# Two-layer decoder trunk with SSM, LRU, window attention and gated FFN

A Trainium2 kernel in Tile, and a series of changes to it. Each change is traced through the code, then its result is given.

For each of two layers, `mixers` projects twelve column chunks of the normalised input in two halves, hands each chunk to a generator chain (SSM, LRU, attention and others), and `proj_part` adds the gated output projection to `x`; `ffn` then does the gated feed-forward part. `CH.step()`, `att_tick` and `background()` advance chains, attention units and queued preparation work such as `ada_slabs` between the matmul groups. PSUM is four tiles of two 2 KiB banks each, given out by `Banks.pair()` and `Banks.one()` at build time, while SBUF work tiles come from `Arena`. The framework derives the waits between engines from the order in which reads and writes of each tile are emitted. Matmuls run on the tensor engine, and vector and scalar engines evacuate the banks.

## The inputs

The reference program's inputs, by name, type and shape:

~~~text
x_prompt: float32 [1, 512, 1024]
x_sample: float32 [8, 4, 1024]
cache_k: float32 [2, 8, 128, 2, 64]
cache_v: float32 [2, 8, 128, 2, 64]
state_ssm_re: float32 [2, 8, 16, 64]
state_ssm_im: float32 [2, 8, 16, 64]
state_lru_h: float32 [2, 8, 256]
state_lru_conv: float32 [2, 8, 3, 256]
state_ffn_conv: float32 [2, 8, 2, 5632]
c_prompt: float32 [1, 1024]
c_sample: float32 [8, 1024]
w_ada: float32 [2, 1024, 6144]
b_ada: float32 [2, 6144]
norm1: float32 [2, 1024]
w_in: float32 [2, 1024, 1536]
q_norm: float32 [2, 64]
k_norm: float32 [2, 64]
sinks: float32 [2, 8]
ssm_a_re: float32 [2, 16, 64]
ssm_a_im: float32 [2, 16, 64]
ssm_b_re: float32 [2, 16, 64, 16]
ssm_b_im: float32 [2, 16, 64, 16]
ssm_c_re: float32 [2, 16, 16, 64]
ssm_c_im: float32 [2, 16, 16, 64]
ssm_d: float32 [2, 256]
ssm_log_dt: float32 [2, 16]
ssm_w_glu: float32 [2, 256, 256]
ssm_b_glu: float32 [2, 256]
lru_conv_w: float32 [2, 4, 256]
lru_conv_b: float32 [2, 256]
lru_w_a: float32 [2, 4, 64, 64]
lru_b_a: float32 [2, 256]
lru_w_i: float32 [2, 4, 64, 64]
lru_b_i: float32 [2, 256]
lru_lambda: float32 [2, 256]
out_norm: float32 [2, 1024]
w_o: float32 [2, 1024, 1024]
norm2: float32 [2, 1024]
ffn_w_up: float32 [2, 1024, 5632]
ffn_conv_w: float32 [2, 3, 5632]
ffn_conv_b: float32 [2, 5632]
ffn_w_down: float32 [2, 2816, 1024]
~~~

## The kernel

This version passes the check below. Parts that the changes do not touch are left out, as marked.

~~~python
import math
from contextlib import ExitStack
import numpy as np
import concourse.bass as bass
import concourse.tile as tile
from concourse import mybir
from concourse._compat import with_exitstack
F32 = mybir.dt.float32
F32R = mybir.dt.float32r
I32 = mybir.dt.int32
AF = mybir.ActivationFunctionType
OP = mybir.AluOpType
AX = mybir.AxisListType
PSUM = bass.MemoryType.PSUM
L = 2
NP = 512
NB = 8
NS = 32
NT = NP + NS
KC = 8
FF = 22
PAST = 1024
WIN = 128
EPS = 1e-6
NEG = -1.0e30
HALF = ((0, 256), (256, 544))
PARTS = ((0, 7), (7, 14), (14, 22))
NF = 11
NG = 13
NMID = 16
PRM = {}
# ... lines 32 to 39 left out
NPRM = _n
IN_SHAPES = {
# ... lines 42 to 47 left out
    "ck": (L, 128, 8, 128), "cv": (L, 128, 8, 128),
    "cos": (128, NT), "sin": (128, NT), "maskp": (128, 256), "masks": (128, 160 * 2),
    "eye": (128, 128), "bones": (128, 128),
}
OUT_SHAPES = {
# ... lines 53 to 56 left out
def _constants():
    half = 32
    inv = np.float32(10000.0) ** (-np.arange(half, dtype=np.float32) / np.float32(half))
    pos = np.concatenate([np.arange(NP), np.tile(PAST + np.arange(4), NB)]).astype(np.float32)
# ... lines 61 to 66 left out
    d = q + WIN - s
    k["maskp"] = np.where((d >= 0) & (d < WIN), 0.0, NEG).astype(np.float32)
    rows = np.arange(128)
    t = rows % 4
    bl = rows // 32
    m = np.full((128, 2, 160), NEG, np.float32)
    for B in range(2):
# ... lines 74 to 82 left out
def _feat(a):
    return a.reshape(a.shape[0], -1, 128).transpose(0, 2, 1)
def _head_order():
    r = []
    for c in range(4):
        r += list(range(c * 64, c * 64 + 64)) + list(range((c + 4) * 64, (c + 4) * 64 + 64))
    return np.array(r)
def layout(I):
    I = {n: np.asarray(a) for n, a in I.items()}
    f = np.float32
    A = {}
# ... lines 94 to 99 left out
    ho = _head_order()
    rows = np.concatenate([ho, np.arange(512, 1024)])
    onorm = I["out_norm"][:, rows]
    p = np.zeros((L, 128, NPRM), f)
    def put(n, a):
        p[:, :, PRM[n][0]:PRM[n][1]] = a
# ... lines 106 to 108 left out
    put("qkn", np.stack([np.tile(I["q_norm"], (1, 2)), np.tile(I["k_norm"], (1, 2))], 2))
# ... lines 110 to 115 left out
    put("sinks", np.tile(np.repeat(I["sinks"], 4, 1), (1, 4))[:, :, None])
    def state(a):
        return a.reshape(L, 8, 128).transpose(0, 2, 1)
# ... lines 119 to 132 left out
    A["win"] = w.reshape(L, 8, 128, 12, 128).transpose(0, 3, 2, 1, 4)
    A["wo"] = I["w_o"][:, rows].reshape(L, 8, 128, 8, 128).transpose(0, 3, 2, 1, 4)
    A["wup"] = I["ffn_w_up"].reshape(L, 8, 128, 44, 128).transpose(0, 3, 2, 1, 4)
    A["wdn"] = I["ffn_w_down"].reshape(L, 22, 128, 8, 128).transpose(0, 3, 2, 1, 4)
# ... lines 137 to 158 left out
    A = {n: np.ascontiguousarray(a) for n, a in A.items()}
# ... lines 160 to 162 left out
def unlayout(O):
# ... lines 164 to 166 left out
    pk = O["opk"].transpose(0, 2, 1).reshape(L, 1, 128, 2, 64)
    pv = O["opv"].reshape(L, 1, 128, 2, 64)
    sm = O["ossm"].transpose(2, 0, 4, 3, 1).reshape(2, L, 9, 16, 64)
    lh = O["olh"].transpose(0, 3, 2, 1).reshape(L, 9, 256)
    lc = O["olc"].transpose(0, 3, 4, 2, 1).reshape(L, 9, 3, 256)
    fc = O["offc"].transpose(0, 3, 4, 2, 1).reshape(L, 9, 2, 5632)
    sk = O["osk"].transpose(0, 2, 3, 1).reshape(L, NB, 128, 2, 64)
    sv = O["osv"].reshape(L, NB, 128, 2, 64)
    res = (yp, ys, pk, pv, sm[0][:, :1], sm[1][:, :1], lh[:, :1], lc[:, :1], fc[:, :1],
           sk, sv, sm[0][:, 1:], sm[1][:, 1:], lh[:, 1:], lc[:, 1:], fc[:, 1:])
    return tuple(np.ascontiguousarray(a) for a in res)
class Arena:
    def __init__(self, tiles):
        self.free = list(tiles)
        self.names = {t.tensor.name: t for t in tiles}
    def get(self):
        return self.free.pop(0)
    def put(self, ap):
        t = self.names[ap.tensor.name]
        assert all(t is not f for f in self.free)
        self.free.append(t)
class Banks:
    def __init__(self, tiles):
        self.tiles = tiles
        self.names = {t.tensor.name: i for i, t in enumerate(tiles)}
        self.free = [(i, b) for i in range(len(tiles)) for b in range(2)]
    def pair(self):
        both = [i for i in range(len(self.tiles)) if (i, 0) in self.free and (i, 1) in self.free]
        i = min(both, key=lambda i: max(self.free.index((i, b)) for b in range(2)))
        self.free.remove((i, 0))
        self.free.remove((i, 1))
        return self.tiles[i]
    def one(self, w=512):
        old = self.free[:max(1, len(self.free) - 2)]
        i, b = ([(i, b) for i, b in old if (i, 1 - b) not in self.free] or old)[0]
        self.free.remove((i, b))
        return self.tiles[i][:, b, :w]
    def put(self, ap, pair=False):
        i = self.names[ap.tensor.name]
        for b in (0, 1) if pair else ((ap.offset % 1024) // 512,):
            assert (i, b) not in self.free
            self.free.append((i, b))
@with_exitstack
def trunk(ctx: ExitStack, tc: tile.TileContext, A, O):
    nc = tc.nc
    V, S, T_, G = nc.vector, nc.scalar, nc.tensor, nc.gpsimd
    cp = ctx.enter_context(tc.tile_pool(name="const", bufs=1))
    lp = ctx.enter_context(tc.tile_pool(name="layer", bufs=2))
    wp = ctx.enter_context(tc.tile_pool(name="wts", bufs=4))
    sp = ctx.enter_context(tc.tile_pool(name="small", bufs=3))
    pp = ctx.enter_context(tc.tile_pool(name="psum", bufs=1, space=PSUM))
    def const(name, shape, dt=F32, pool=cp):
        return pool.tile(list(shape), dt, name=name)
    PS = Banks([pp.tile([128, 2, 512], F32, name=f"bank{i}") for i in range(4)])
    pair, one = PS.pair, PS.one
    hs = [(const(f"hh{i}", (128, NT), F32R), const(f"hl{i}", (128, NT), F32R)) for i in range(KC)]
    perm = [const(f"f{i}", (128, 548)) for i in range(NF)]
    AR = Arena(perm)
    def T(w=NT):
        return AR.get()[:, :w]
    def free(*aps):
        for ap in aps:
            AR.put(ap)
    def W(w):
        return sp.tile([128, 288], F32, tag="half", name="half", bufs=4)[:, :w]
    def flat(ps):
        return ps.rearrange("p a b -> p (a b)")[:, 256:800]
    def halves(ps):
        return ps[:, 0, 256:512], ps[:, 1, 0:288]
    def act(out, in_, f, bias=0.0, scale=1.0, **kw):
        return S.activation(out, in_, f, bias=bias, scale=scale, **kw)
    def stt(out, a, s, b, op0, op1, **kw):
        return V.scalar_tensor_tensor(out, a, s, b, op0=op0, op1=op1, **kw)
    def ts(out, a, s1, s2=None, op0=OP.mult, op1=None):
        if s2 is None:
            return V.tensor_scalar(out, a, s1, None, op0=op0)
        return V.tensor_scalar(out, a, s1, s2, op0=op0, op1=op1)
    def f32(ap):
        return ap.bitcast(F32)
# ... lines 246 to 251 left out
    ALPHA = {}
# ... lines 253 to 256 left out
    def neg_rstd(ss, n, out, tmp):
        a, eb = ALPHA[n]
        act(out, ss, AF.Abs_reciprocal_sqrt, bias=eb, scale=a / n)
        act(tmp, out, AF.Square)
        stt(tmp, ss, n * EPS, tmp, OP.add, OP.mult)
        stt(out, tmp, 1.5 * math.sqrt(a), out, OP.subtract, OP.mult)
    def stage(src, kt):
        raw = wp.tile([128, 8, 128], F32, tag="raw", name="raw", bufs=3)[:, :kt]
        nc.sync.dma_start(raw, src)
        hi = wp.tile([128, 8, 128], F32R, tag="whi", name="whi")[:, :kt]
        lo = wp.tile([128, 8, 128], F32R, tag="wlo", name="wlo")[:, :kt]
        S.copy(hi, raw)
        V.tensor_sub(lo, raw, f32(hi))
        return hi, lo
    def mm3(out, w, k, r, sl, first, last):
        a, b = sl
        for i, (wi, ri) in enumerate(((0, 0), (0, 1), (1, 0))):
            T_.matmul(out, w[wi][:, k, :], r[ri][:, a:b], start=first and i == 0, stop=last and i == 2)
    LY = [dict() for _ in range(L)]
    def params(l):
        d = LY[l]
        prm = lp.tile([128, NPRM], F32, name="prm")
        nc.sync.dma_start(prm, A["prm"][l])
        d["prm"] = lambda n: prm[:, PRM[n][0]:PRM[n][1]]
    def ada_slabs(l, banks):
        d = LY[l]
        for bank in banks:
            if bank == 0:
                d["mod"] = lp.tile([128, 48, 9], F32, name="mod")
            ps = None
            for k in range(8):
                for hf in range(2):
                    raw = wp.tile([128, 4, 256], F32, tag="ada", name="ada", bufs=2)
                    nc.sync.dma_start(raw, A["wada"][l, bank, k, hf])
                    if ps is None:
                        ps = one()
                    for g in range(4):
                        T_.matmul(ps[32 * g:32 * g + 32, hf * 256:hf * 256 + 256], silu[:, k, :], raw[:, g, :],
                                  start=(k == 0 and hf == 0), stop=(k == 7), skip_group_check=True)
                    yield
            row = T(512)
            S.copy(row, ps)
            PS.put(ps)
            yield
            pt = one()
            for cb in range(4):
                T_.transpose(pt[:, cb * 128:cb * 128 + 128], row[:, cb * 128:cb * 128 + 128], eye)
            free(row)
            src = pt.rearrange("p (c g r) -> p g c r", c=4, g=4)[:, :, :, 0:9]
            dst = d["mod"][:, bank * 16:bank * 16 + 16, :].rearrange("p (g c) r -> p g c r", g=4)
            b = d["prm"]("bada")[:, bank * 16:bank * 16 + 16].rearrange("p (g c) -> p g c", g=4)
            V.tensor_tensor(dst, src, b[:, :, :, None].to_broadcast([128, 4, 4, 9]), op=OP.add)
            PS.put(pt)
            if bank == 1:
                d["gates"] = True
            if bank == 0:
                d["nal1"] = alpha(l, "norm1", 8)
            if bank == 2:
                d["nal2"] = alpha(l, "norm2", 32)
            yield
    def alpha(l, n, at):
        d = LY[l]
        nn = lp.tile([128, 8], F32, name="neg_" + n)
        ts(nn, d["prm"](n), -1.0)
        o = lp.tile([128, 8, 9], F32, name="al_" + n)
        stt(o, d["mod"][:, at:at + 8, :], 1.0, nn[:, :, None].to_broadcast([128, 8, 9]), OP.add, OP.mult)
        return o
    MAGIC = 12582912.0
    def accurate_exp(out, xin, w):
        t = [sp.tile([128, 8], F32, tag=f"ex{i}", name=f"ex{i}", bufs=1)[:, :w] for i in range(4)]
        xc, k, fr, pl = t
        ts(xc, xin, -87.0, 88.0, OP.max, OP.min)
        ts(k, xc, 1.0 / math.log(2.0), MAGIC, OP.mult, OP.add)
        ts(k, k, MAGIC, None, OP.subtract)
        stt(fr, k, -0.693359375, xc, OP.mult, OP.add)
        stt(fr, k, 2.12194440054690583e-4, fr, OP.mult, OP.add)
        ts(pl, fr, 1.0 / 5040.0)
        for cc in (720.0, 120.0, 24.0, 6.0, 2.0, 1.0):
            stt(pl, pl, 1.0 / cc, fr, OP.add, OP.mult)
        ki = sp.tile([128, 8], I32, tag="exi", name="exi", bufs=1)[:, :w]
        ts(ki, k, 127.0, 8388608.0, OP.add, OP.mult)
        stt(out, pl, 1.0, ki.bitcast(F32), OP.add, OP.mult)
    def cmul(ore, oim, ar, ai, br, bi, t):
        V.tensor_mul(t, ai, bi)
        V.tensor_mul(ore, ar, br)
        V.tensor_sub(ore, ore, t)
        V.tensor_mul(t, ai, br)
        V.tensor_mul(oim, ar, bi)
        V.tensor_add(oim, oim, t)
    def ssm_params(l):
        d = LY[l]
        P = d["prm"]
        c = [0]
        def s8():
            c[0] += 1
            return lp.tile([128, 8], F32, name=f"sp{c[0]}", bufs=1)
# ... lines 353 to 364 left out
        stt(f, nn, -c3, f, OP.mult, OP.add)
        ts(f, f, -3.1415925, 3.1415925, OP.max, OP.min)
        si, co = s8(), s8()
        act(si, f, AF.Sin)
# ... lines 369 to 405 left out
    def bc(ap, w):
        return ap[:, :, None].to_broadcast([128, 4, w])
    def emit_tab(l, h, name, ap):
        d = LY[l]
        if l == 0 and h == 0:
            d[name, h] = ap
            return
        scr = tc.dram_tile([128, 512], F32, name=f"tab_{name}{h}")
        G.dma_start(scr, ap)
        free(ap)
        d[name, h] = scr
    def load_tabs(l, h):
        d = LY[l]
        if l == 0 and h == 0:
            return
        for name in ("br", "bi", "er", "ei", "cr", "ci", "tz"):
            t = T(512)
            nc.sync.dma_start(t, d[name, h])
            d[name, h] = t
    def ssm_tables(l, h):
        d = LY[l]
        pw, kap = d["pw"], d["kap"]
        q = slice(4 * h, 4 * h + 4)
# ... lines 429 to 457 left out
        yield
        pk = one()
        for part, (bb, c0, cc) in enumerate(((Brv, raw[:, 2], Crv), (Biv, C0i, Civ))):
            for jj in range(4):
                rows = slice(32 * jj, 32 * jj + 32)
                T_.matmul(pk[rows, 0:32], bb[:, jj, 3, :], c0[:, jj, :], start=part == 0, stop=part == 1,
                          skip_group_check=True)
            for jj in range(4):
                rows = slice(32 * jj, 32 * jj + 32)
                T_.matmul(pk[rows, 32:128], bb[:, jj, 3, :],
                          cc[:, jj, 0:3].rearrange("p d c -> p (d c)"), start=False, stop=part == 1,
                          skip_group_check=True)
        kk = sp.tile([128, 128], F32, tag="kk", name="kk", bufs=2)
        S.copy(kk, pk[:, :128])
# ... lines 472 to 486 left out
        for n, z in (("br", Br), ("bi", Bi)):
            yield
            ps = one()
            for jj in range(4):
                T_.transpose(ps[:, jj * 128:jj * 128 + 128], z[:, jj * 128:jj * 128 + 128], eye)
            o = T(512)
            S.copy(o, ps)
# ... lines 494 to 496 left out
    def ssm_rot(l):
        d = LY[l]
        E = []
        for h in range(2):
# ... lines 501 to 533 left out
    def lru_params(l):
        d = LY[l]
        P = d["prm"]
        s2 = [lp.tile([128, 2], F32, name=f"lq{i}", bufs=1) for i in range(7)]
# ... lines 538 to 552 left out
        sp2 = lp.tile([128, 2], F32, name="sp2", bufs=1)
        spm4 = lp.tile([128, 2], F32, name="spm4", bufs=1)
# ... lines 555 to 557 left out
        for n in ("lba", "lbi", "glub"):
            o = lp.tile([128, 2], F32, name="h" + n, bufs=1)
            ts(o, P(n), 0.5)
            d["h" + n] = o
        o = lp.tile([128, 8], F32, name="won", bufs=1)
# ... lines 563 to 566 left out
        o = lp.tile([128, 1], F32, name="wk", bufs=1)
        ts(o, P("qkn")[:, 1:2], -1.0)
        d["wk"] = o
        o = lp.tile([128, 4, 2], F32, name="nsink", bufs=1)
        ts(o, P("sink").rearrange("p (g c) -> p c g", g=2), -1.0)
        d["nsink"] = o
        o = lp.tile([128, 1], F32, name="nsinks", bufs=1)
        ts(o, P("sinks"), -1.0)
        d["nsinks"] = o
    SQ = {}
    def sq_accum(c, hf):
        a, b = HALF[hf]
        if c == 0:
            SQ[hf] = sp.tile([128, 288], F32, tag=f"sqacc{hf}", name="sqacc", bufs=1)[:, :b - a]
            act(SQ[hf], x[:, c, a:b], AF.Square)
        else:
            s = W(b - a)
            act(s, x[:, c, a:b], AF.Square)
            V.tensor_add(SQ[hf], SQ[hf], s)
    def norm_half(l, hf, al, sh):
# ... lines 587 to 590 left out
        nr = sp.tile([128, 288], F32, tag=f"nr{hf}", name="nr", bufs=1)[:, :w]
# ... lines 592 to 603 left out
    def split(src, dst):
        S.copy(dst[0], src)
        V.tensor_sub(dst[1], src, f32(dst[0]))
    def residual(ps, g, c, hf):
        a, b = HALF[hf]
        stt(x[:, c, a:a + 256], ps[:, :256], g[:, c, 0:1], x[:, c, a:a + 256], OP.mult, OP.add)
        if hf:
            t = sp.tile([128, 32], F32, tag="rs", name="rs")
            tv = t.rearrange("p (b t) -> p b t", t=4)
            V.tensor_tensor(tv, ps[:, 256:288].rearrange("p (b t) -> p b t", t=4),
                            g[:, c, 1:9, None].to_broadcast([128, 8, 4]), op=OP.mult)
            V.tensor_add(x[:, c, NP:NT], x[:, c, NP:NT], t)
    def half_matmul(hf, lhsT, rhs):
        a, b = HALF[hf]
        ps = one(b - a)
        for i, (w, r) in enumerate(zip(lhsT, rhs)):
            T_.matmul(ps, w, r[:, a:b], start=i == 0, stop=i == len(rhs) - 1)
        return ps
    def seq4(ap):
        return ap.rearrange("p (b t) -> p b t", t=4)
    class Mix:
        pass
    def swap_dma(dst, src):
        for i in range(4):
            o = (i ^ 1) * 32
            nc.sync.dma_start(dst[32 * i:32 * i + 32], src[o:o + 32])
# ... lines 630 to 670 left out
    def u_post(pss, scr):
# ... lines 672 to 680 left out
        U_ = T()
        U = U_.rearrange("p (j k) -> p j k", j=4)
# ... lines 683 to 686 left out
    def ssm_chain(l, h, M, pss):
        d = LY[l]
        scr = tc.dram_tile([128, 544], F32, name=f"uscr{l}{h}")
        U = u_post(pss, scr)
# ... lines 691 to 693 left out
        def j4(n):
            return d[n, h].rearrange("p (j k) -> p j k", j=4)
# ... lines 696 to 710 left out
        for i in range(2):
            for jj in range(4):
                T_.matmul(pv[:, i, jj], bs[i][:, jj, :], U[:, jj, 0:8],
                          start=(i == 0 and jj == 0), stop=True, skip_group_check=True)
        free(*bs)
        wr, wi = wri
# ... lines 717 to 726 left out
        H = []
# ... lines 728 to 735 left out
        t8 = sp.tile([128, 4, 8], F32, tag="t8", name="t8", bufs=2)
# ... lines 737 to 752 left out
        free(gr, gi, t, er, ei)
        M.back = True
        V.tensor_copy(M.ost[:, 0, q, 0:1], H[0][:, :, 136:137])
        V.tensor_copy(M.ost[:, 1, q, 0:1], H[1][:, :, 136:137])
        yield 3
        g = T()
        for b in range(2):
            yp = one()
            for t_ in (2 * b, 2 * b + 1):
                o = yp[:, (t_ % 2) * 136:(t_ % 2) * 136 + 136]
                ops = ((tz[:, :, 32 * t_:32 * t_ + 32], U), (ca[0][:, :, t_], H[0][:, :, 0:136]),
                       (ca[1][:, :, t_], H[1][:, :, 0:136]))
                for i, (w, r) in enumerate(ops):
                    for jj in range(4):
                        T_.matmul(o[32 * jj:32 * jj + 32], w[:, jj], r[:, jj], start=i == 0, stop=i == 2,
                                  skip_group_check=True)
            src = yp[:, 0:272].rearrange("p (t k) -> p t k", t=2)
            act(g[:, 0:NP].rearrange("p (k t) -> p t k", t=4)[:, 2 * b:2 * b + 2], src[:, :, 8:136],
# ... lines 771 to 782 left out
    def glu_chain(l, M):
        d = LY[l]
        os = []
        for m in range(2):
# ... lines 787 to 798 left out
    def out_norm(l, M, os, at, n):
        d = LY[l]
        sq = T()
        act(sq, os[0], AF.Square)
# ... lines 803 to 814 left out
        free(sq)
        while not M.win_done:
            yield 1
        for i, o in enumerate(os):
# ... lines 819 to 823 left out
    def lru_chain(l, c, M, ps):
        d = LY[l]
        w = d["prm"]("lcw")[:, 4 * c:4 * c + 4]
        pf = flat(ps)
# ... lines 828 to 833 left out
        for k in (2, 1, 0):
# ... lines 835 to 837 left out
            stt(xs[:, :, 0:sh], st[:, :, k:3], w[:, k:k + 1], xs[:, :, 0:sh], OP.mult, OP.add)
        PS.put(ps, True)
        yield 2
        tt = []
# ... lines 842 to 863 left out
        t8 = sp.tile([128, 8], F32, tag="lt8", name="lt8", bufs=2)
# ... lines 865 to 871 left out
    def yg_chain(l, c, M, ps):
        yg = T()
        act(yg, flat(ps), AF.Gelu_apprx_tanh)
        PS.put(ps, True)
        yield 1
        while M.hl[c] is None:
            yield 1
        V.tensor_mul(M.hl[c], M.hl[c], yg)
# ... lines 880 to 884 left out
    def q_chain(l, c, M, ps):
        d = LY[l]
        pf = flat(ps)
        qw, sq, qs = T(), T(), T()
        act(qw, pf, AF.Identity, scale=d["prm"]("qkn")[:, 0:1])
        act(sq, pf, AF.Square)
        PS.put(ps, True)
        swap_dma(qs, qw)
        yield 1
        pr = one(64)
        for j in range(4):
            T_.matmul(pr[:, 2 * j:2 * j + 2], sq[:, 128 * j:128 * j + 128], M.bones[:, 0:128:64],
                      start=True, stop=True, skip_group_check=True)
        T_.matmul(pr[:, 32:64], M.bones, sq[:, NP:NT], start=True, stop=True, skip_group_check=True)
        r = sp.tile([128, 2, 8], F32, tag="qr", name="qr", bufs=4)
        neg_rstd(pr[:, 0:8], 64, r[:, 0], r[:, 1])
        ts(r[:, 0], r[:, 0], 0.125)
        rs = sp.tile([128, 2, 32], F32, tag="qrs", name="qrs", bufs=2)
        neg_rstd(pr[:, 32:64], 64, rs[:, 0], rs[:, 1])
        PS.put(pr)
        V.tensor_mul(qw, qw, M.cos)
        V.tensor_mul(qs, qs, M.sin)
        V.tensor_add(qw, qw, qs)
        stt(qw[:, NP:NT], qw[:, NP:NT], -1.0, rs[:, 0], OP.mult, OP.mult)
        free(sq, qs)
        M.q[c] = qw
        M.r[c] = r[:, 0].rearrange("p (j g) -> p j g", j=4)
        for j in range(4):
            M.units.append((c, j))
        if c == 3:
            yield 1
            yield from sample_chain(l, M)
    def att_S(l, M, u):
        d = LY[l]
        c, j = u
        nk = 256 if j else 128
        k0 = (j - 1) * 128 if j else 0
        ps = [one(256), one(256)]
        sm = M.pool.tile([128, 2, 257], F32, tag="sm", name="sm", bufs=2)
        st = sp.tile([128, 3, 2], F32, tag="st", name="st", bufs=4)
        V.tensor_copy(sm[:, :, nk:nk + 1], d["nsink"][:, c, :, None])
        for g in range(2):
            rows = slice(64 * g, 64 * g + 64)
            T_.matmul(ps[g][:, 0:nk], M.q[c][rows, j * 128:j * 128 + 128], M.k[rows, k0:k0 + nk],
                      start=True, stop=True)
        for g in range(2):
            V.tensor_tensor_reduce(out=sm[:, g, 0:nk], in0=ps[g][:, 0:nk], in1=M.maskp[:, 256 - nk:256],
                                   scale=M.r[c][:, j, g:g + 1], scalar=d["nsink"][:, c, g:g + 1],
                                   op0=OP.add, op1=OP.min, accum_out=st[:, 0, g:g + 1])
            PS.put(ps[g])
        pm = M.pool.tile([128, 2, 257], F32, tag="pm", name="pm", bufs=2)
        for g in range(2):
            act(pm[:, g, 0:nk + 1], sm[:, g, 0:nk + 1], AF.Exp, bias=st[:, 0, g:g + 1], scale=-1.0,
                accum_out=st[:, 1, g:g + 1])
        V.reciprocal(st[:, 2], st[:, 1])
        for g in range(2):
            ts(pm[:, g, 0:nk], pm[:, g, 0:nk], st[:, 2, g:g + 1])
        return pm
    def att_T(l, M, u, pm):
        c, j = u
        nb = 2 if j else 1
        pt = one()
        for kb in range(nb):
            for g in range(2):
                i = kb * 2 + g
                T_.transpose(pt[:, i * 128:i * 128 + 128], pm[:, g, kb * 128:kb * 128 + 128], eye)
        pts = T(512)
        S.copy(pts[:, 0:256 * nb], pt[:, 0:256 * nb])
        PS.put(pt)
        return pts
    def att_V(l, M, u, pts):
        c, j = u
        nb = 2 if j else 1
        o = one(128)
        for kb in range(nb):
            for g in range(2):
                i = kb * 2 + g
                rows = slice(64 * g, 64 * g + 64)
                T_.matmul(o[rows, :], M.vt[:, j - nb + 1 + kb, rows], pts[:, i * 128:i * 128 + 128],
                          start=kb == 0, stop=kb == nb - 1, skip_group_check=True)
        S.copy(M.q[c][:, j * 128:j * 128 + 128], o)
        PS.put(o)
        free(pts)
    def att_tick(l, M):
        p = M.pipe
        if p[1] is not None:
            u, pts = p[1]
            att_V(l, M, u, pts)
            p[1] = None
        if p[0] is not None:
            u, pm = p[0]
            p[1] = (u, att_T(l, M, u, pm))
            p[0] = None
        if M.units:
            u = M.units.pop(0)
            p[0] = (u, att_S(l, M, u))
        return bool(M.units) or p[0] is not None or p[1] is not None
    def sample_load(l, M):
        M.ck, M.cv = [], []
        for B in range(2):
            a, b = T(512).rearrange("p (b j) -> p b j", b=4), T(512).rearrange("p (b j) -> p b j", b=4)
            nc.sync.dma_start(a, A["ck"][l, :, 4 * B:4 * B + 4])
            nc.sync.dma_start(b, A["cv"][l, :, 4 * B:4 * B + 4])
            M.ck.append(a)
            M.cv.append(b)
            G.dma_start(O["osk"][l, :, 4 * B:4 * B + 4, 0:124], a[:, :, 4:128])
            G.dma_start(O["osv"][l, 4 * B:4 * B + 4, 0:124].rearrange("b j d -> j b d"), b[4:128])
    def sample_chain(l, M):
        d = LY[l]
        k, q = M.k, M.q
        sample_load(l, M)
# ... lines 996 to 998 left out
        for g in range(2):
            rows = slice(64 * g, 64 * g + 64)
            for c in range(4):
                S.copy(qv[rows, :, g, c], seq4(q[c][rows, NP:NT]))
        yield 1
        pb = one(320)
        ps = pb.rearrange("p (B k) -> p B k", B=2)
        for B in range(2):
            for bl in range(4):
                r = slice(32 * bl, 32 * bl + 32)
                T_.matmul(ps[r, B, 0:128], qs[:, 128 * B + 32 * bl:128 * B + 32 * bl + 32], M.ck[B][:, bl],
                          start=True, stop=True, skip_group_check=True)
        for B in range(2):
            T_.matmul(ps[:, B, 128:160], qs[:, 128 * B:128 * B + 128], k[:, NP:NT], start=True, stop=True,
                      skip_group_check=True)
        free(qs, *M.ck)
        sm_ = T(320)
        sm = sm_.rearrange("p (B k) -> p B k", B=2)
        stt(sm, ps, 0.125, M.masks.rearrange("p (B k) -> p B k", B=2), OP.mult, OP.add)
        PS.put(pb)
        st = sp.tile([128, 4, 2], F32, tag="sts", name="sts", bufs=1)
        V.tensor_reduce(st[:, 0], sm, axis=AX.X, op=OP.max)
        nsk = d["nsinks"].to_broadcast([128, 2])
        stt(st[:, 0], st[:, 0], -1.0, nsk, OP.mult, OP.min)
        V.tensor_sub(st[:, 1], st[:, 0], nsk)
        act(st[:, 1], st[:, 1], AF.Exp)
        for B in range(2):
            act(sm[:, B], sm[:, B], AF.Exp, bias=st[:, 0, B:B + 1], accum_out=st[:, 2, B:B + 1])
        V.tensor_add(st[:, 1], st[:, 1], st[:, 2])
        V.reciprocal(st[:, 3], st[:, 1])
        for B in range(2):
            ts(sm[:, B], sm[:, B], st[:, 3, B:B + 1])
        yield 1
        pt = one()
        for B in range(2):
            T_.transpose(pt[:, 128 * B:128 * B + 128], sm[:, B, 0:128], eye)
            T_.transpose(pt[0:32, 256 + 128 * B:384 + 128 * B], sm[:, B, 128:160], eye)
        free(sm_)
        pts = T(512)
# ... lines 1038 to 1040 left out
        yield 1
        o = one(256)
        T_.matmul(o, M.vn, pts[0:32, 256:512], start=True, stop=False, skip_group_check=True)
        for b in range(8):
            T_.matmul(o[:, 32 * b:32 * b + 32], M.cv[b // 4][:, b % 4], pts[:, 32 * b:32 * b + 32],
                      start=False, stop=b == 7, skip_group_check=True)
        free(pts, *M.cv)
        ov = o.rearrange("p (b g c t) -> p b g c t", b=8, g=2, c=4)
        for g in range(2):
            rows = slice(64 * g, 64 * g + 64)
            for c in range(4):
                S.copy(seq4(M.q[c][rows, NP:NT]), ov[rows, :, g, c])
        PS.put(o)
    class Chains:
        def __init__(self):
            self.c = []
        def add(self, g):
            n = next(g, None)
            if n is not None:
                self.c.append([g, n])
        def step(self):
            for e in list(self.c):
                e[1] -= 1
                if e[1] <= 0:
                    n = next(e[0], None)
                    if n is None:
                        self.c.remove(e)
                    else:
                        e[1] = n
    bg = []
    def background(n=1):
        for _ in range(n):
            while bg:
                try:
                    next(bg[0])
                    break
                except StopIteration:
                    bg.pop(0)
    def flush():
        while bg:
            background()
    def mixers(l, pool):
        d = LY[l]
        mod = d["mod"]
        sh1 = mod[:, 0:8]
        M = Mix()
# ... lines 1087 to 1089 left out
        M.q, M.r, M.o, M.g, M.hl = {}, {}, set(), [None, None], [None, None]
        for n in ("bones", "maskp", "masks", "cos", "sin"):
            setattr(M, n, const(n, A[n].shape, pool=pool))
        for n, sh in (("gate", (128, 2, 2, 128)), ("glu", (128, 2, 256)), ("lruh", (128, 2, 8)),
# ... lines 1094 to 1096 left out
        CH = Chains()
        order = (0, 1, 3, 2, 8, 9, 10, 11, 4, 5, 6, 7)
        wch = {}
        def fetch(n):
            if n < 12 and order[n] not in wch:
                wch[order[n]] = stage(A["win"][l, order[n]], 8)
        fetch(0)
        fetch(1)
        norm_half(l, 0, d["nal1"], sh1)
        fetch(2)
        norm_half(l, 1, d["nal1"], sh1)
        for n in ("gate", "glu", "lruh", "lruc"):
            nc.sync.dma_start(getattr(M, n), A[n][l])
        for n in ("bones", "maskp", "masks", "cos", "sin"):
            nc.sync.dma_start(getattr(M, n), A[n])
        def run(i, hf, o):
            for k in range(KC):
                mm3(o, wch[i], k, hs[k], HALF[hf], k == 0, k == KC - 1)
        first = {}
        for hf in range(2):
            for i in (0, 1, 3):
                a, b = HALF[hf]
                first[i, hf] = one(b - a)
                run(i, hf, first[i, hf])
                if hf:
                    pss = (first[i, 0], first[i, 1])
                    CH.add(v_chain(l, M, pss) if i == 3 else ssm_chain(l, i, M, pss))
            if hf == 0:
                fetch(3)
        for n in range(3, 12):
            i = order[n]
            fetch(n + 1)
            ps = pair()
            for hf in range(2):
                run(i, hf, halves(ps)[hf])
                CH.step()
                background()
                if M.units or any(z is not None for z in M.pipe):
                    att_tick(l, M)
            if n == 11:
                M.win_done = True
            if i == 2:
                CH.add(k_chain(l, M, ps))
            elif i in (8, 9):
                CH.add(lru_chain(l, i - 8, M, ps))
            elif i in (10, 11):
                CH.add(yg_chain(l, i - 10, M, ps))
            else:
                CH.add(q_chain(l, i - 4, M, ps))
        while not M.o >= {4, 5, 6, 7}:
            CH.step()
            att_tick(l, M)
        proj_part(l, M, CH, (4, 5, 6, 7), False)
        while CH.c:
            CH.step()
        while att_tick(l, M):
            pass
        for _ in out_norm(l, M, [M.q[c] for c in range(4)], 0, 512):
            pass
        free(M.k)
        flush()
        proj_part(l, M, CH, (0, 1, 2, 3), True)
    def proj_part(l, M, CH, ks, final):
        while "gates" not in LY[l]:
            background()
        g1 = LY[l]["mod"][:, 16:24]
        ws = {}
        def fetch(i):
            if i < 8 and i not in ws:
                ws[i] = stage(A["wo"][l, i, :, ks[0]:ks[0] + 4], 4)
        fetch(0)
        fetch(1)
        skew = 3 if final else 0
        seq = []
        for i in range(8 + skew):
            if i < 8:
                seq.append((i, 0))
            if i >= skew:
                seq.append((i - skew, 1))
        for i, hf in seq:
            if hf == 0:
                fetch(i + 1)
            a, b = HALF[hf]
            o = one(b - a)
            for k in range(4):
                mm3(o, ws[i], k, hs[ks[k]], HALF[hf], k == 0, k == 3)
            residual(o, g1, i, hf)
            PS.put(o)
            if final:
                sq_accum(i, hf)
            else:
                CH.step()
                att_tick(l, M)
                background()
    def ffn(l, pool):
        d = LY[l]
        mod = d["mod"]
        sh2, g2 = mod[:, 24:32], mod[:, 40:48]
        fw = d["prm"]("fcw").rearrange("p (c k) -> p c k", k=3)
        fb = d["prm"]("fcb")
        MR = Arena([pool.tile([128, NT], F32R, name=f"mid{i}") for i in range(NMID)])
        ffco = pool.tile([128, 44, 8, 2], F32, name="ffco")
        fco = pool.tile([128, 44, 9, 2], F32, name="fco")
        work = [(f, v) for f in range(FF) for v in range(2)]
        ws = {}
        def fetch(n):
            if n < len(work) and n not in ws:
                f, v = work[n]
                ws[n] = stage(A["wup"][l, f + 22 * v], 8)
# ... lines 1206 to 1223 left out
        def conv(c, ps):
# ... lines 1225 to 1229 left out
            for k in (1, 0):
                s = 2 - k
                stt(a[:, s:NP], pf[:, 0:NP - s], fw[:, c, k:k + 1], a[:, s:NP], OP.mult, OP.add)
                stt(av[:, :, s:4], pv[:, :, 0:4 - s], fw[:, c, k:k + 1], av[:, :, s:4], OP.mult, OP.add)
            PS.put(ps, True)
            V.tensor_add(av[:, :, 0:2], av[:, :, 0:2], ffco[:, c])
            return a
        def up(f):
            acc = []
            pv = [pair(), pair()] if f == 0 else [None, None]
            seq = ((0, 0), (1, 0), (0, 1), (1, 1)) if f == 0 else ((0, 0), (0, 1), (1, 0), (1, 1))
            for v, hf in seq:
                n = 2 * f + v
                fetch(n + 1)
                if pv[v] is None:
                    pv[v] = pair()
                o = halves(pv[v])[hf]
                for k in range(KC):
                    mm3(o, ws[n], k, hs[k], HALF[hf], k == 0, k == KC - 1)
                if hf:
                    acc.append(conv(f + 22 * v, pv[v]))
                    background()
            act(acc[0], acc[0], AF.Gelu_apprx_tanh)
            V.tensor_mul(acc[0], acc[0], acc[1])
# ... lines 1254 to 1256 left out
        def down(f0, f1, last):
            n = f1 - f0
            wd = {}
            def fetchd(i):
                if i < 8 and i not in wd:
                    wd[i] = stage(A["wdn"][l, i, :, f0:f1], n)
            fetchd(0)
# ... lines 1264 to 1271 left out
            for i, hf in seq:
                if hf == 0:
                    fetchd(i + 1)
                a, b = HALF[hf]
                o = one(b - a)
                for k in range(n):
                    mm3(o, wd[i], k, mid[f0 + k], HALF[hf], k == 0, k == n - 1)
                residual(o, g2, i, hf)
                PS.put(o)
                if last and l + 1 < L:
                    sq_accum(i, hf)
                if last and l + 1 == L and hf == 1:
                    nc.sync.dma_start(O["ox"][:, i], x[:, i])
                background()
            for f in range(f0, f1):
                MR.put(mid[f][0])
                MR.put(mid[f][1])
        nf = 0
        for pi, (f0, f1) in enumerate(PARTS):
            last = pi == len(PARTS) - 1
            while nf < min(f1 + (0 if last else 1), FF):
                up(nf)
                nf += 1
            down(f0, f1, last)
        G.dma_start(O["offc"][l], fco)
    def tables(l):
        ssm_params(l)
        yield
        lru_params(l)
        yield
        yield from ssm_rot(l)
        for hh in range(2):
            yield from ssm_tables(l, hh)
# ... lines 1305 to 1313 left out
    for l in range(L):
        with tc.tile_pool(name=f"mix{l}", bufs=1, reuse_waits="tile") as pool:
            AR.free += [pool.tile([128, 548], F32, name=f"g{i}") for i in range(NG)]
# ... lines 1317 to 1340 left out
            AR.free = [t for t in AR.free if any(t is p for p in perm)]
            assert len(AR.free) == NF, len(AR.free)
        with tc.tile_pool(name=f"ffn{l}", bufs=1, reuse_waits="tile") as pool:
            if l + 1 < L:
# ... lines 1345 to 1349 left out
def kernel(**inputs):
# ... lines 1351 to 1355 left out
    for n, a in arrays.items():
        feed[f"in_{n}_dram"] = a
        A[n] = nc.dram_tensor(f"in_{n}_dram", a.shape, mybir.dt.from_np(a.dtype), kind="ExternalInput").ap()
    for n, s in OUT_SHAPES.items():
        O[n] = nc.dram_tensor(f"out_{n}_dram", s, F32, kind="ExternalOutput").ap()
# ... lines 1361 to 1365 left out
~~~

## The check

Each version is built for the chip and then run in the instruction-level simulator with its race detector on. The run must end, and the outputs must be finite and agree with the reference within bounds. A version can fail by a data race (a PSUM bank conflict among them), a semaphore race, a deadlock, NaN or inf, wrong values, a read of memory that it has not written, or a refusal by the build. The simulator fills memory that was never written with NaN and refuses most reads of bytes that still belong to an earlier tile. Tile gives a tile its slot at its first write; tiles of one tag take their slots in the order in which the code first writes them, while other ready work may be reordered; a deadlock over slots is found when the kernel is built.

## Change 1, to the kernel above

This one passes the check and is taken as given; some later changes start from it.

~~~diff
--- before.py
+++ after.py
@@ -191,14 +191,15 @@
         self.names = {t.tensor.name: i for i, t in enumerate(tiles)}
         self.free = [(i, b) for i in range(len(tiles)) for b in range(2)]
     def pair(self):
-        both = [i for i in range(len(self.tiles)) if (i, 0) in self.free and (i, 1) in self.free]
-        i = min(both, key=lambda i: max(self.free.index((i, b)) for b in range(2)))
-        self.free.remove((i, 0))
-        self.free.remove((i, 1))
-        return self.tiles[i]
+        for i, b in self.free:
+            if (i, 1 - b) in self.free:
+                self.free.remove((i, 0))
+                self.free.remove((i, 1))
+                return self.tiles[i]
+        raise RuntimeError("no pair of banks")
     def one(self, w=512):
-        old = self.free[:max(1, len(self.free) - 2)]
-        i, b = ([(i, b) for i, b in old if (i, 1 - b) not in self.free] or old)[0]
+        pick = [(i, b) for i, b in self.free if (i, 1 - b) not in self.free] or self.free[::-1]
+        i, b = pick[0]
         self.free.remove((i, b))
         return self.tiles[i][:, b, :w]
     def put(self, ap, pair=False):
@@ -1130,7 +1131,8 @@
             for hf in range(2):
                 run(i, hf, halves(ps)[hf])
                 CH.step()
-                background()
+                if n >= 6:
+                    background()
                 if M.units or any(z is not None for z in M.pipe):
                     att_tick(l, M)
             if n == 11:
~~~

## Change 2, to the kernel above

~~~diff
--- before.py
+++ after.py
@@ -1130,7 +1130,8 @@
             for hf in range(2):
                 run(i, hf, halves(ps)[hf])
                 CH.step()
-                background()
+                if n >= 6:
+                    background()
                 if M.units or any(z is not None for z in M.pipe):
                     att_tick(l, M)
             if n == 11:
@@ -1157,8 +1158,6 @@
         flush()
         proj_part(l, M, CH, (0, 1, 2, 3), True)
     def proj_part(l, M, CH, ks, final):
-        while "gates" not in LY[l]:
-            background()
         g1 = LY[l]["mod"][:, 16:24]
         ws = {}
         def fetch(i):
~~~

The change calls `background()` in the chunk loop of `mixers` only from `n >= 6` and removes the loop in `proj_part` that waits for `"gates"`. Two things are to be checked: whether `ada_slabs` has written bank 1 of `mod` before the first `proj_part` emits its reads of `g1`, and whether `pair()` and `one()` find free banks under the shifted order of background steps.

`ada_slabs` needs 18 resumptions for one bank: 8 values of `k` times 2 of `hf` make 16, the next runs `S.copy(row, ps)`, and the eighteenth emits the transposes and the `V.tensor_tensor` into `d["mod"]`. Bank 0 is finished when `norm_half` takes `d["nal1"]`; bank 1 follows it, and is taken as not yet begun there, since the lines that queue it are left out. The chunk loop now calls `background()` for `n` from 6 to 11, twice each, which is 12 resumptions and ends at `k` = 5, `hf` = 1. The loop `while not M.o >= {4, 5, 6, 7}:` steps only `CH` and `att_tick`.

`proj_part` then takes `g1` at once. Its first `residual(o, g1, i, hf)` passes `g[:, c, 0:1]`, column 16 of `mod`, to `stt`, and the `background()` of that pass comes after it. No write of the column has been emitted, so nothing holds the read back and it meets memory never written.

The banks are in order: the pair, the slab accumulator and two score banks make five of eight, and one slab bank at a `pair()` call breaks only one tile of four.

Verdict: it reads memory that it has not written, or goes out of bounds.

Result: the version read memory that it had not written, or went out of bounds.

~~~text
RuntimeError: Attempt to read data for sbuf tensor mod_133 (id: 52) accessed memory that's uninitialized
~~~

## Change 3, on top of change 1

~~~diff
--- before.py
+++ after.py
@@ -308,8 +308,6 @@
             b = d["prm"]("bada")[:, bank * 16:bank * 16 + 16].rearrange("p (g c) -> p g c", g=4)
             V.tensor_tensor(dst, src, b[:, :, :, None].to_broadcast([128, 4, 4, 9]), op=OP.add)
             PS.put(pt)
-            if bank == 1:
-                d["gates"] = True
             if bank == 0:
                 d["nal1"] = alpha(l, "norm1", 8)
             if bank == 2:
@@ -920,19 +918,20 @@
         c, j = u
         nk = 256 if j else 128
         k0 = (j - 1) * 128 if j else 0
-        ps = [one(256), one(256)]
+        pb = one()
+        ps = pb.rearrange("p (g k) -> p g k", g=2)
         sm = M.pool.tile([128, 2, 257], F32, tag="sm", name="sm", bufs=2)
         st = sp.tile([128, 3, 2], F32, tag="st", name="st", bufs=4)
         V.tensor_copy(sm[:, :, nk:nk + 1], d["nsink"][:, c, :, None])
         for g in range(2):
             rows = slice(64 * g, 64 * g + 64)
-            T_.matmul(ps[g][:, 0:nk], M.q[c][rows, j * 128:j * 128 + 128], M.k[rows, k0:k0 + nk],
-                      start=True, stop=True)
+            T_.matmul(ps[:, g, 0:nk], M.q[c][rows, j * 128:j * 128 + 128], M.k[rows, k0:k0 + nk],
+                      start=True, stop=True, skip_group_check=True)
         for g in range(2):
-            V.tensor_tensor_reduce(out=sm[:, g, 0:nk], in0=ps[g][:, 0:nk], in1=M.maskp[:, 256 - nk:256],
+            V.tensor_tensor_reduce(out=sm[:, g, 0:nk], in0=ps[:, g, 0:nk], in1=M.maskp[:, 256 - nk:256],
                                    scale=M.r[c][:, j, g:g + 1], scalar=d["nsink"][:, c, g:g + 1],
                                    op0=OP.add, op1=OP.min, accum_out=st[:, 0, g:g + 1])
-            PS.put(ps[g])
+        PS.put(pb)
         pm = M.pool.tile([128, 2, 257], F32, tag="pm", name="pm", bufs=2)
         for g in range(2):
             act(pm[:, g, 0:nk + 1], sm[:, g, 0:nk + 1], AF.Exp, bias=st[:, 0, g:g + 1], scale=-1.0,
@@ -1159,8 +1158,6 @@
         flush()
         proj_part(l, M, CH, (0, 1, 2, 3), True)
     def proj_part(l, M, CH, ks, final):
-        while "gates" not in LY[l]:
-            background()
         g1 = LY[l]["mod"][:, 16:24]
         ws = {}
         def fetch(i):
~~~

The change removes the `"gates"` flag and the loop in `proj_part` that waits for it, and puts both groups' scores in `att_S` into one bank, `pb`. Two things are to be checked: whether the `start=True` matmul of the second group leaves the first group's scores intact, and whether the `background()` steps before the first `proj_part` suffice to write `mod[:, 16:24]`.

`pb` is one half of a tile, 512 fp32 or 2 KiB, so it is one bank. Group 0 writes columns 0 to `nk`, group 1 columns from 256, and each output covers all 128 partitions. The second `start=True` clears written-bits and keeps data, and group 0 is complete after its one matmul, so the flags do no harm. The operands do: `rows` is partitions 0-63 for group 0 and 64-127 for group 1, two row tiles of the array. The Trainium skill's PSUM page says that different row tiles may not write one bank and quadrant together and that software must order them. The first reader, `V.tensor_tensor_reduce`, comes after both matmuls, so no wait separates them. Unit (0, 0), 128 columns wide, already collides.

The second place is faulty too. Bank 1 needs 18 resumptions of `ada_slabs`, 16 slabs and two finishing steps, and `n` = 6 to 11 gives 12, with no loop left to add the rest. The collision is met first: `att_S` runs at `n` = 9, one step after the first `q_chain` is added, ahead of `proj_part`.

Verdict: it fails with a data race.

Result: the version failed with a data race.

~~~text
PsumBankConflict: PSUM bank conflict (core 0): PE WRITE(bank3_73) and the earlier PE WRITE(bank3_73) both use PSUM bank 6, partitions 0-31, and nothing orders them: the earlier instruction is PE instruction #881 and engine PE is only synchronized with PE instructions through #858. PSUM collision: two Tensor Engine matmuls from different row tiles (stationary operands at SBUF partitions 0 and 64, tiling mode 64x128) write the same PSUM bank quadrant (partitions 0-127 and 0-127) without ordering. The PE array runs different row tiles of one tiling mode concurrently; on trn2 this is NRT error 1004 (PSUM_COLLISION) at 4 or more fp32 columns per matmul and silently wrong sums at 1-2 columns. Order the two with a semaphore wait, or put them on different banks. (neuron-cc's scheduler fences such pairs, in a pass concourse does not run; Tile serializes the accesses to each PSUM bank.)
[cut]
~~~

## Change 4, on top of change 1

This one passes the check and is taken as given; a later change starts from it.

~~~diff
--- before.py
+++ after.py
@@ -308,8 +308,6 @@
             b = d["prm"]("bada")[:, bank * 16:bank * 16 + 16].rearrange("p (g c) -> p g c", g=4)
             V.tensor_tensor(dst, src, b[:, :, :, None].to_broadcast([128, 4, 4, 9]), op=OP.add)
             PS.put(pt)
-            if bank == 1:
-                d["gates"] = True
             if bank == 0:
                 d["nal1"] = alpha(l, "norm1", 8)
             if bank == 2:
@@ -1131,8 +1129,7 @@
             for hf in range(2):
                 run(i, hf, halves(ps)[hf])
                 CH.step()
-                if n >= 6:
-                    background()
+                background()
                 if M.units or any(z is not None for z in M.pipe):
                     att_tick(l, M)
             if n == 11:
@@ -1159,8 +1156,6 @@
         flush()
         proj_part(l, M, CH, (0, 1, 2, 3), True)
     def proj_part(l, M, CH, ks, final):
-        while "gates" not in LY[l]:
-            background()
         g1 = LY[l]["mod"][:, 16:24]
         ws = {}
         def fetch(i):
~~~

## Change 5, on top of change 4

~~~diff
--- before.py
+++ after.py
@@ -918,19 +918,20 @@
         c, j = u
         nk = 256 if j else 128
         k0 = (j - 1) * 128 if j else 0
-        ps = [one(256), one(256)]
+        pb = one()
+        ps = pb.rearrange("p (g k) -> p g k", g=2)
         sm = M.pool.tile([128, 2, 257], F32, tag="sm", name="sm", bufs=2)
         st = sp.tile([128, 3, 2], F32, tag="st", name="st", bufs=4)
         V.tensor_copy(sm[:, :, nk:nk + 1], d["nsink"][:, c, :, None])
         for g in range(2):
             rows = slice(64 * g, 64 * g + 64)
-            T_.matmul(ps[g][:, 0:nk], M.q[c][rows, j * 128:j * 128 + 128], M.k[rows, k0:k0 + nk],
-                      start=True, stop=True)
+            T_.matmul(ps[:, g, 0:nk], M.q[c][rows, j * 128:j * 128 + 128], M.k[rows, k0:k0 + nk],
+                      start=True, stop=True, skip_group_check=True)
         for g in range(2):
-            V.tensor_tensor_reduce(out=sm[:, g, 0:nk], in0=ps[g][:, 0:nk], in1=M.maskp[:, 256 - nk:256],
+            V.tensor_tensor_reduce(out=sm[:, g, 0:nk], in0=ps[:, g, 0:nk], in1=M.maskp[:, 256 - nk:256],
                                    scale=M.r[c][:, j, g:g + 1], scalar=d["nsink"][:, c, g:g + 1],
                                    op0=OP.add, op1=OP.min, accum_out=st[:, 0, g:g + 1])
-            PS.put(ps[g])
+        PS.put(pb)
         pm = M.pool.tile([128, 2, 257], F32, tag="pm", name="pm", bufs=2)
         for g in range(2):
             act(pm[:, g, 0:nk + 1], sm[:, g, 0:nk + 1], AF.Exp, bias=st[:, 0, g:g + 1], scale=-1.0,
~~~

The change makes `att_S` take one bank, `pb`, for the scores of both groups and return it after both reductions, where it took two. Two things are to be checked: whether the first group's scores in `pb` survive the second group's `start=True` matmul until they are reduced, and whether `one()` and `pair()` still find free banks with the altered order of `PS.free`.

`pb = one()` is a single 2 KiB bank, split by `rearrange` into two runs of 256 columns. Both matmuls write all 128 partitions of it, `nk` columns each, 128 for `j` = 0 and 256 otherwise. Clearing by the second `start=True` touches written-bits only, and group 0 needs no further accumulation. Its stationary operand, however, is `M.q[c]` on partitions 0-63, and that of group 1 is on partitions 64-127. These are two row tiles, which the array can run together. The Trainium skill's PSUM page reports a collision error for such writes into one bank and quadrant from 4 fp32 columns up.

Nothing between the two calls waits: the next instructions are the two `V.tensor_tensor_reduce`, which read after both, and `skip_group_check=True` orders nothing. The first unit therefore has two unordered writers of all four quadrants of `pb`.

Allocation is not the trouble. `att_S` takes one bank where it took two, so the chunk loop's pair, the slab accumulator and `pb` make four of eight, and `PS.put(pb)` after both reductions returns the right half by its offset.

Verdict: it fails with a data race.

Result: the version failed with a data race.

~~~text
PsumBankConflict: PSUM bank conflict (core 0): PE WRITE(bank2_72) and the earlier PE WRITE(bank2_72) both use PSUM bank 5, partitions 0-31, and nothing orders them: the earlier instruction is PE instruction #852 and engine PE is only synchronized with PE instructions through #831. PSUM collision: two Tensor Engine matmuls from different row tiles (stationary operands at SBUF partitions 0 and 64, tiling mode 64x128) write the same PSUM bank quadrant (partitions 0-127 and 0-127) without ordering. The PE array runs different row tiles of one tiling mode concurrently; on trn2 this is NRT error 1004 (PSUM_COLLISION) at 4 or more fp32 columns per matmul and silently wrong sums at 1-2 columns. Order the two with a semaphore wait, or put them on different banks. (neuron-cc's scheduler fences such pairs, in a pass concourse does not run; Tile serializes the accesses to each PSUM bank.)
[cut]
~~~

## Change 6, to the kernel above

~~~diff
--- before.py
+++ after.py
@@ -919,19 +919,20 @@
         c, j = u
         nk = 256 if j else 128
         k0 = (j - 1) * 128 if j else 0
-        ps = [one(256), one(256)]
+        pb = one()
+        ps = pb.rearrange("p (g k) -> p g k", g=2)
         sm = M.pool.tile([128, 2, 257], F32, tag="sm", name="sm", bufs=2)
         st = sp.tile([128, 3, 2], F32, tag="st", name="st", bufs=4)
         V.tensor_copy(sm[:, :, nk:nk + 1], d["nsink"][:, c, :, None])
         for g in range(2):
             rows = slice(64 * g, 64 * g + 64)
-            T_.matmul(ps[g][:, 0:nk], M.q[c][rows, j * 128:j * 128 + 128], M.k[rows, k0:k0 + nk],
-                      start=True, stop=True)
+            T_.matmul(ps[:, g, 0:nk], M.q[c][rows, j * 128:j * 128 + 128], M.k[rows, k0:k0 + nk],
+                      start=True, stop=True, skip_group_check=True)
         for g in range(2):
-            V.tensor_tensor_reduce(out=sm[:, g, 0:nk], in0=ps[g][:, 0:nk], in1=M.maskp[:, 256 - nk:256],
+            V.tensor_tensor_reduce(out=sm[:, g, 0:nk], in0=ps[:, g, 0:nk], in1=M.maskp[:, 256 - nk:256],
                                    scale=M.r[c][:, j, g:g + 1], scalar=d["nsink"][:, c, g:g + 1],
                                    op0=OP.add, op1=OP.min, accum_out=st[:, 0, g:g + 1])
-            PS.put(ps[g])
+        PS.put(pb)
         pm = M.pool.tile([128, 2, 257], F32, tag="pm", name="pm", bufs=2)
         for g in range(2):
             act(pm[:, g, 0:nk + 1], sm[:, g, 0:nk + 1], AF.Exp, bias=st[:, 0, g:g + 1], scale=-1.0,
@@ -1130,7 +1131,8 @@
             for hf in range(2):
                 run(i, hf, halves(ps)[hf])
                 CH.step()
-                background()
+                if n >= 6:
+                    background()
                 if M.units or any(z is not None for z in M.pipe):
                     att_tick(l, M)
             if n == 11:
~~~

The change puts both groups' scores in `att_S` into one bank, `pb`, and calls `background()` in the chunk loop of `mixers` only from `n >= 6`. Two things are to be checked: whether the loop on `"gates"` in `proj_part` gets bank 1 of `mod` written before `g1` is read, and whether the second `start=True` matmul into `pb` preserves the first group's scores.

`d["gates"] = True` follows the `V.tensor_tensor` of bank 1, which writes `mod[:, 16:32]`. The chunk loop makes 12 `background()` calls, `n` from 6 to 11, against the 18 resumptions that a bank takes. `proj_part` still opens with `while "gates" not in LY[l]:`, which resumes `bg` until the flag is set and only then forms `g1`. That place holds.

In `att_S`, `pb` is one 2 KiB bank, with group 0 in columns 0 to `nk` and group 1 from column 256. The second `start=True` clears bits and leaves data, so the flags preserve the first scores. The two matmuls contract over partitions 0-63 and 64-127 of `M.q[c]` and `M.k`, which puts them on different row tiles, and both write all 128 partitions. By the Trainium skill's PSUM page such writes to one bank and quadrant at the same time collide, and the hardware does not arbitrate. They are issued back to back, and their readers, the `V.tensor_tensor_reduce` calls, come after both. With the first unit's 128 columns each, two unordered matmuls write the same bank.

Verdict: it fails with a data race.

Result: the version failed with a data race.

~~~text
PsumBankConflict: PSUM bank conflict (core 0): PE WRITE(bank3_73) and the earlier PE WRITE(bank3_73) both use PSUM bank 6, partitions 0-31, and nothing orders them: the earlier instruction is PE instruction #783 and engine PE is only synchronized with PE instructions through #757. PSUM collision: two Tensor Engine matmuls from different row tiles (stationary operands at SBUF partitions 0 and 64, tiling mode 64x128) write the same PSUM bank quadrant (partitions 0-127 and 0-127) without ordering. The PE array runs different row tiles of one tiling mode concurrently; on trn2 this is NRT error 1004 (PSUM_COLLISION) at 4 or more fp32 columns per matmul and silently wrong sums at 1-2 columns. Order the two with a semaphore wait, or put them on different banks. (neuron-cc's scheduler fences such pairs, in a pass concourse does not run; Tile serializes the accesses to each PSUM bank.)
[cut]
~~~
